# A change to a kernel

A Trainium2 kernel in Tile. Each change is traced through the code before it is run; then its result is given, and at the end why.

## The inputs

From the reference program:

~~~python
D_MODEL = 1024
BATCH = 1
SEQ = 2048
DEPTH = 1
DEC_BATCH = 8
DEC_SEQ = 8
PAST_LEN = 512
PAGE_SIZE = 128
N_META = 16
MIX_WIDTH = D_MODEL
ATTN_WIDTH = MIX_WIDTH // 2
LRU_WIDTH = MIX_WIDTH - ATTN_WIDTH
HEAD_DIM = 64
N_HEADS = ATTN_WIDTH // HEAD_DIM
LRU_BLOCKS = 8
LRU_BLOCK_W = LRU_WIDTH // LRU_BLOCKS
LRU_C = 8.0
CONV_WIDTH = 4
D_FF = 4 * D_MODEL
Q_BLOCK = 128
RMS_EPS = 1e-6
SB_BIAS_INIT = -6.0
kernel_name = "hymba_stickbreak_rglru_decode_step"
_drawn_inputs = setup_inputs
def setup_inputs(seed: int = 0) -> dict:
    key = jax.random.key(seed)
    ks = jax.random.split(key, 24)
    n_pages = PAST_LEN // PAGE_SIZE
    n_pool = (DEC_BATCH * n_pages * 5) // 4
    f32 = jnp.float32
    nrm = lambda k, s, sc: jax.random.normal(k, s, f32) * sc
    page_table = jax.random.permutation(ks[0], n_pool)[:DEC_BATCH * n_pages].reshape(DEC_BATCH, n_pages).astype(jnp.int32)
    u = jax.random.uniform(ks[1], (DEPTH, LRU_WIDTH), f32, 0.9, 0.999)
    s = u ** (1.0 / LRU_C)
    lru_lambda = jnp.log(s) - jnp.log1p(-s)
    return {
        'x_prompt': nrm(ks[2], (BATCH, SEQ, D_MODEL), 1.0),
        'x_sample': nrm(ks[3], (DEC_BATCH, DEC_SEQ, D_MODEL), 1.0),
        'cache_k': nrm(ks[4], (DEPTH, n_pool, PAGE_SIZE, N_HEADS, HEAD_DIM), 1.0),
        'cache_v': nrm(ks[5], (DEPTH, n_pool, PAGE_SIZE, N_HEADS, HEAD_DIM), 1.0),
        'state_h': nrm(ks[6], (DEPTH, DEC_BATCH, LRU_WIDTH), 0.5),
        'state_conv': nrm(ks[7], (DEPTH, DEC_BATCH, CONV_WIDTH - 1, LRU_WIDTH), 1.0),
        'page_table': page_table,
        'meta_tokens': nrm(ks[8], (N_META, D_MODEL), 1.0),
        'g_mix_pre': 1.0 + nrm(ks[9], (DEPTH, D_MODEL), 0.05),
        'g_mix_post': 1.0 + nrm(ks[10], (DEPTH, D_MODEL), 0.05),
        'g_mlp_pre': 1.0 + nrm(ks[11], (DEPTH, D_MODEL), 0.05),
        'g_mlp_post': 1.0 + nrm(ks[12], (DEPTH, D_MODEL), 0.05),
        'w_in': nrm(ks[13], (DEPTH, D_MODEL, 3 * ATTN_WIDTH + 2 * LRU_WIDTH), D_MODEL ** -0.5),
        'sb_bias': SB_BIAS_INIT + nrm(ks[23], (DEPTH, N_HEADS), 0.1),
        'conv_w': nrm(ks[14], (DEPTH, CONV_WIDTH, LRU_WIDTH), CONV_WIDTH ** -0.5),
        'conv_b': nrm(ks[15], (DEPTH, LRU_WIDTH), 0.01),
        'w_gate_a': nrm(ks[16], (DEPTH, LRU_BLOCKS, LRU_BLOCK_W, LRU_BLOCK_W), LRU_BLOCK_W ** -0.5),
        'b_gate_a': nrm(ks[17], (DEPTH, LRU_WIDTH), 0.1),
        'w_gate_x': nrm(ks[18], (DEPTH, LRU_BLOCKS, LRU_BLOCK_W, LRU_BLOCK_W), LRU_BLOCK_W ** -0.5),
        'b_gate_x': nrm(ks[19], (DEPTH, LRU_WIDTH), 0.1),
        'lru_lambda': lru_lambda,
        'w_out': nrm(ks[20], (DEPTH, MIX_WIDTH, D_MODEL), MIX_WIDTH ** -0.5),
        'w_up': nrm(ks[21], (DEPTH, D_MODEL, D_FF), D_MODEL ** -0.5),
        'w_down': nrm(ks[22], (DEPTH, D_FF, D_MODEL), D_FF ** -0.5),
    }
def setup_inputs(seed=0):
    import zlib
    import numpy as np
    out = dict(_drawn_inputs(seed))
    spreads = {}
    factors = {'sb_bias': 34.712, 'b_gate_a': 2.683, 'cache_k': 8.0, 'cache_v': 8.0}
    for name, (base, spread) in spreads.items():
        noise = np.random.default_rng([zlib.crc32(name.encode()), seed]).standard_normal(out[name].shape)
        drawn = base * np.exp(spread * noise) if base else spread * noise
        out[name] = __import__('jax').numpy.asarray(drawn.astype(out[name].dtype))
    for name, factor in factors.items():
        out[name] = (out[name] * factor).astype(out[name].dtype)
    return out
~~~

## The kernel

This version passes the check below. Parts that the changes do not touch are left out, as marked.

~~~python
import numpy as np
import concourse.bass as bass
import concourse.bacc as bacc
import concourse.tile as tile
from concourse import mybir
from concourse.bass_utils import run_bass_kernel_spmd
F32 = mybir.dt.float32
F32R = mybir.dt.float32r
BF16 = mybir.dt.bfloat16
I32 = mybir.dt.int32
AF = mybir.ActivationFunctionType
ALU = mybir.AluOpType
PSUM = bass.MemoryType.PSUM
P = 128
DM = 1024
KC = 8
NH = 8
HD = 64
NMETA = 16
SB = 512
DB = 8
DS = 8
NSAMP = DB * DS
NPAGE = 4
EPS = 1e-6
BIG = -float(2.0**100)
G0 = 1.5957691216057308
G1 = 0.07135481627159986
class Work:
    def __init__(self):
        self.now, self.debt, self.rate = 0.0, 0.0, 0.0
        self.side, self.cur, self.gen = [], None, None
# ... lines 33 to 48 left out
    def tick(self, c):
        self.now += c
        self.debt = min(self.debt + c * self.rate, 8.0)
        while self.debt > 0 and self.step():
            pass
    def burst(self, us):
        d = self.debt
        self.debt = us
        while self.debt > 0 and self.step():
            pass
        self.debt = d
# ... lines 60 to 66 left out
def _program(tc, I, O, NSB, NSC):
    nc = tc.nc
    pools = {"left": [], "right": []}
    work = Work()
# ... lines 71 to 81 left out
    def T(p, shape, dt, tag, bufs=1):
        uid[0] += 1
        return p.tile(shape, dt, name=f"{tag}_{uid[0]}", tag=tag, bufs=bufs)
    ps = pool("ps", space=PSUM)
    const = pool("const")
    wp = pool("wp")
    xp_ = pool("xp")
    att = pool("att", side="right")
# ... lines 90 to 98 left out
    for s in range(NSB):
        for ct in list(range(4, 8)) + list(range(8, 12)) + list(range(0, 4)):
            seq.append(I["w_in"][ct])
        for c in range(4):
            seq.append(I["w_in"][12 + c])
            seq.append(I["w_in"][16 + c])
    out_w = [I["w_out"][hf, kp] for hf in range(2) for kp in range(4)]
    seq += out_w
    for s in range(NSB):
        for sc in range(NSC):
            seq += [I["w_up"][sc * 8 + f] for f in range(8)]
            seq += [I["w_down"][sc, 0, kp] for kp in range(4)]
# ... lines 111 to 116 stand in the diff
            t = T(wp, [P, 1024], F32, "wraw", 2)
            nc.sync.dma_start(t, seq[n].rearrange("p a b -> p (a b)"))
            wraw[n] = t
    def w_split(n):
        if n < len(seq) and n not in wsp:
            w_load(n)
# ... lines 123 to 129 stand in the diff
        n = wpos[0]
        wpos[0] += 1
        w_split(n)
        w_load(n + 1)
        w_split(n + 1)
        w_load(n + 2)
        return wsp.pop(n)
    def gemm(ahi, alo, chunks, after_k=None):
        whi, wlo = (t.rearrange("p (k m) -> p k m", k=KC) for t in w_next())
        outs = []
        for ci, (a, b) in enumerate(chunks):
            acc = psD()
            o = acc[:, 0:b - a]
            for k in range(KC):
                nc.tensor.matmul(o, whi[:, k, :], ahi(k, a, b), start=(k == 0), stop=False)
                nc.tensor.matmul(o, whi[:, k, :], alo(k, a, b), start=False, stop=False)
                nc.tensor.matmul(o, wlo[:, k, :], ahi(k, a, b), start=False, stop=(k == KC - 1))
                if after_k is not None and ci == len(chunks) - 1:
                    after_k(k)
                if k in (2, 5, 7):
                    work.tick(0.64 * (b - a) / SB * (3 if k < 7 else 2))
            outs.append(o)
        return outs
    def gemm_nat(hi, lo, rows, sample, evac, after=None):
        accs = [psD() for _ in range(rows)]
# ... lines 155 to 161 stand in the diff
                    if j < rows:
                        h, l = hi(k, j), lo(k, j)
                        nc.tensor.matmul(accs[j], h, whi[:, kk, :], start=st, stop=False)
                        nc.tensor.matmul(accs[j], l, whi[:, kk, :], start=False, stop=False)
                        nc.tensor.matmul(accs[j], h, wlo[:, kk, :], start=False, stop=sp)
                    else:
                        h = sample(k)
                        nc.tensor.matmul(sacc, h, whi[:, kk, :], start=st, stop=False)
                        nc.tensor.matmul(sacc, h, wlo[:, kk, :], start=False, stop=sp)
                if kp == 3:
                    evac(j, accs[j] if j < rows else sacc)
                if after is not None:
                    after(kp, j)
                work.tick(1.28)
# ... lines 176 to 192 stand in the diff
    def xsrc(s, j):
        return I["x_prompt"][(4 * s + j) * P:(4 * s + j + 1) * P, :]
    xpool = [None]
    def x_load(src, rows):
        t = T(xpool[0], [P, DM], F32, "x", 2)
        nc.sync.dma_start(t[:rows], src)
        return t
    def xpose_k(ys, k, gT, hi, lo, extra=None):
        t = psT()
        for j, y in enumerate(ys):
            nc.tensor.transpose(t[:, j * P:(j + 1) * P], y[:, k * P:(k + 1) * P], ident)
        n = len(ys) * P
        nc.scalar.activation(hi[:, 0:n], t[:, 0:n], AF.Identity, scale=gT[:, k:k + 1])
        nc.vector.scalar_tensor_tensor(lo[:, 0:n], t[:, 0:n], gT[:, k:k + 1], hi[:, 0:n].bitcast(F32),
                                       op0=ALU.mult, op1=ALU.subtract)
        if extra is not None:
            y, rows, h2, l2 = extra
            t = psT()
            nc.tensor.transpose(t[:, 0:rows], y[:rows, k * P:(k + 1) * P], ident[:rows, :rows])
            nc.scalar.activation(h2, t[:, 0:rows], AF.Identity, scale=gT[:, k:k + 1])
# ... lines 213 to 224 stand in the diff
        st = {}
        def C(shape, dt, name):
            return T(const, shape, dt, name)
        def C1(shape, dt, name):
            return T(p1, shape, dt, name)
        gt = C([P, 2, KC], F32, "gT")
        nc.sync.dma_start(gt, I["gT"])
        st["g_pre"], st["g_mlp"] = gt[:, 0], gt[:, 1]
        identb = C([P, P], BF16, "identb")
        nc.gpsimd.tensor_copy(identb, ident)
        mk = T(p1, [P, P], F32, "spad", 2)
# ... lines 236 to 253 left out
        st.update(bias=bias, nbias=nbias, brow=brow, nbrow=nbrow)
# ... lines 255 to 297 left out
        c4 = C([P, 4], F32, "c4")
        nc.vector.scalar_tensor_tensor(c4, q, 2.0, m, op0=ALU.mult, op1=ALU.add)
        cm8 = C([P, 4], F32, "cm8")
        nc.vector.tensor_scalar(cm8, c4, -8.0, None, op0=ALU.mult)
        nc.vector.tensor_scalar(c4, c4, 4.0, None, op0=ALU.mult)
# ... lines 303 to 314 left out
    W = SB + NMETA + NSAMP
    def first_norms(p1, ahi, alo):
        tiles = [(0, NMETA, I["meta_tokens"])]
# ... lines 318 to 321 left out
        for i, (col, rows, src) in enumerate(tiles):
            xt = T(xp_, [P, DM], F32, "y", 4)
# ... lines 324 to 328 left out
            for b in range(2):
                t = psT()
                tv = t[:, 0:4 * rows].rearrange("p (k r) -> p k r", k=4)
# ... lines 332 to 336 left out
    def prep(s):
        ys = []
# ... lines 339 to 345 left out
    def inproj(s, p1, K, ahi, alo):
        N = SB + (NMETA + NSAMP if s == 0 else 0)
        NP = SB + (NMETA if s == 0 else 0)
        o0 = NMETA if s == 0 else 0
        pos0 = 0 if s == 0 else NMETA + SB * s
        chunks = [(0, 296), (296, 592)] if s == 0 else [(0, SB)]
        hi_ = lambda k, a, b: ahi[:, k, a:b]
        lo_ = lambda k, a, b: alo[:, k, a:b]
        def stage(nm, d, bufs=2):
            return T(p1, [P, W], d, nm, bufs)
        for c in range(4):
            outs = gemm(hi_, lo_, chunks)
            kf, hi, lo = stage("sf", F32), stage("sh", F32R), stage("sl", F32R, 1)
            for (a, b), o in zip(chunks, outs):
                nc.scalar.copy(kf[:, a:b], o)
            nc.sync.dma_start(O["k_prompt"][c * P:(c + 1) * P, pos0:pos0 + NP], kf[:, 0:NP])
            nc.scalar.copy(hi[:, 0:NP], kf[:, 0:NP])
            nc.vector.tensor_tensor(lo[:, 0:NP], kf[:, 0:NP], hi[:, 0:NP].bitcast(F32), op=ALU.subtract)
# ... lines 364 to 400 stand in the diff
                tv = t[0:NMETA, 0:P].rearrange("p (h d) -> p h d", h=2)
                vm = T(p1, [NMETA, 2, 2, HD], F32R, "vm", 2)
                nc.scalar.copy(vm[:, :, 0, :], tv)
                nc.vector.tensor_tensor(vm[:, :, 1, :], tv, vm[:, :, 0, :].bitcast(F32), op=ALU.subtract)
                nc.sync.dma_start(vmd[:, 2 * c:2 * c + 2], vm.rearrange("p h e d -> p h (e d)").bitcast(F32))
                t = psT()
                nc.tensor.transpose(t[0:NSAMP, 0:P], vf[:, NP:N], ident)
                nc.scalar.copy(K["vns"][:, c * P:(c + 1) * P], t[0:NSAMP, 0:P])
        held = None
        for c in range(4):
            outs = gemm(hi_, lo_, chunks)
            if held is not None:
                v_rest(*held)
            vf = stage("sf", F32)
            for (a, b), o in zip(chunks, outs):
                nc.scalar.copy(vf[:, a:b], o)
            nc.sync.dma_start(O["v_prompt"][c * P:(c + 1) * P, pos0:pos0 + NP], vf[:, 0:NP])
            if s == 0:
                nc.sync.dma_start(O["v_sample"][c * P:(c + 1) * P, :], vf[:, NP:N])
            held = (c, vf)
        for c in range(4):
            outs = gemm(hi_, lo_, chunks)
            if held is not None:
                v_rest(*held)
                held = None
            hi, lo = stage("sh", F32R), stage("sl", F32R, 1)
# ... lines 427 to 437 stand in the diff
                    src = outs[1][64 * hh:64 * hh + 64, a0:a0 + NSAMP].rearrange("p (t b q) -> p t b q", t=4, b=2)
                    for bb in range(2):
# ... lines 440 to 488 stand in the diff
            else:
                nc.gpsimd.tensor_copy(xp[:, 0:3], K["convc"][:, c, :])
            for (a, b), o in zip(chunks, outs):
# ... lines 492 to 498 stand in the diff
                                               op0=ALU.mult, op1=ALU.add)
            if s == 0:
                spad = T(p1, [P, DB, DS + 3], F32, "spad", 2)
                nc.gpsimd.tensor_copy(spad[:, :, 0:3], K["sconv"][:, c])
                nc.gpsimd.tensor_copy(spad[:, :, 3:3 + DS], xp[:, 3 + NP:3 + N].rearrange("p (b t) -> p b t", b=DB))
                nc.gpsimd.tensor_copy(K["csamp"][:, c], spad[:, :, DS:DS + 3])
                xs = xc[:, NP:N].rearrange("p (b t) -> p b t", b=DB)
                nc.vector.tensor_scalar(xs, spad[:, :, 0:DS], cw[:, c, 0:1], K["cb"][:, c:c + 1], op0=ALU.mult, op1=ALU.add)
                for j in range(1, 4):
                    nc.vector.scalar_tensor_tensor(xs, spad[:, :, j:j + DS], cw[:, c, j:j + 1], xs, op0=ALU.mult, op1=ALU.add)
            nxt = None
            if c == 2 and s + 1 < NSB:
                ys = prep(s + 1)
            if c == 3 and s + 1 < NSB:
                def nxt(k):
                    if k > 0:
                        xpose_k(ys, k - 1, K["g_pre"], ahi[:, k - 1], alo[:, k - 1])
            outs = gemm(hi_, lo_, chunks, after_k=nxt)
            if nxt is not None:
                nxt(KC)
            g = T(p1, [P, W], F32, "g")
# ... lines 520 to 533 stand in the diff
            nc.sync.dma_start(O["conv_prompt"], K["convc"])
        if s == 0:
            nc.sync.dma_start(O["h_sample"], K["hsamp"])
            nc.sync.dma_start(O["conv_sample"], K["csamp"])
    WB = 9
    def chain(S, n, bias, nbias, carry):
        beta = T(att, [P, 512], F32, "beta", WB)
        keep = T(att, [P, 512], F32, "keep", 2)
        pb = T(att, [P, 513], F32, "pb", 2)
        nc.scalar.activation(keep[:, 0:n], S, AF.Sigmoid, bias=nbias, scale=-0.125)
        nc.scalar.activation(beta[:, 0:n], S, AF.Sigmoid, bias=bias, scale=0.125)
        if carry is None:
            nc.gpsimd.memset(pb[:, n:n + 1], 1.0)
            init = 1.0
        else:
            nc.gpsimd.tensor_copy(pb[:, n:n + 1], carry)
            init = carry
        kr = keep[:, 0:n][:, ::-1]
        nc.vector.tensor_tensor_scan(pb[:, 0:n][:, ::-1], kr, kr, init, op0=ALU.mult, op1=ALU.bypass)
        cn = T(att, [P, 1], F32, "carry", 12)
        nc.gpsimd.tensor_copy(cn, pb[:, 0:1])
        nc.vector.tensor_tensor(beta[:, 0:n], beta[:, 0:n], pb[:, 1:n + 1], op=ALU.mult)
        return beta, cn
    def attn(s, K):
        live = {"w": 0, "kv": 0, "kvt": 0}
        tq, vq, heads = [], [], {}
        step = [0]
# ... lines 561 to 567 stand in the diff
                heads[h] = {"q": q, "kt": kt, "carry": [None] * 4, "out": None}
            return heads.get(h)
        kvs = {}
        def kv_load(n):
            if n < len(groups) and n not in kvs:
                h, g = groups[n]
                t = T(att, [P, 1024], F32R, "kv", 3)
                if g == 0:
# ... lines 576 to 590 stand in the diff
                nc.tensor.matmul(S[:, mask:mask + P], K["identb"], K["maskb"], start=False, stop=True)
            w, H["carry"][i] = chain(S[:, 0:n], n, K["bias"][:, h:h + 1], K["nbias"][:, h:h + 1], H["carry"][i])
            live["w"] += 1
            return w
        def emit_T(it):
            t = psT()
            kn, i0 = it["kn"], it["i0"]
            for (i, w, c0) in it["parts"]:
                nc.tensor.transpose(t[0:kn, i * P:(i + 1) * P], w[:, c0:c0 + kn], ident)
            cs = slice(i0 * P, 512)
            hi = T(att, [P, SB], F32R, "wth", 3)
            lo = T(att, [P, SB], F32R, "wtl", 3)
# ... lines 603 to 606 left out
            vq.append(it)
            return 0.6 * (4 - i0) / 4
        def emit_V(it):
            H, cs, kn = it["H"], it["cs"], it["kn"]
            if it["first"]:
                H["out"] = psO()
            nc.tensor.matmul(H["out"][:, cs], it["v"], it["hi"][0:kn, cs], start=it["first"], stop=False)
            nc.tensor.matmul(H["out"][:, cs], it["v"], it["lo"][0:kn, cs], start=False, stop=it["last"])
            if it["endg"]:
                live["kv"] -= 1
            if it["top"]:
                live["kvt"] -= 1
# ... lines 619 to 632 stand in the diff
                if g == s:
                    head(h + 1) if live["kvt"] < 3 else None
                while live["kv"] > 2:
                    yield None
                kv_load(n)
                kv_load(n + 1)
# ... lines 639 to 650 stand in the diff
                        yield None
                    wtop = logits(H, h, 3, H["kt"][:, 0:P], P, 0)
                    yield 0.6
                ws = []
# ... lines 655 to 661 stand in the diff
                    ws.append(logits(H, h, i, kap, m, mask))
                    if i < 3:
                        yield 1.25 * m / 512
                tl = []
                if g == s:
                    for j in range(3):
                        vap, c0, kn = vt[4 * s + j]
                        tl.append((vap, kn, j, [(i, ws[i], c0) for i in range(j, 4)]))
                    tl.append((H["kt"][:, P:2 * P], P, 3, [(3, wtop, 0)]))
                    vap, c0, kn = vt[4 * s - 1]
                    tl.append((vap, kn, 0, [(i, ws[i], c0) for i in range(4)]))
# ... lines 673 to 683 left out
        src = s_items()
# ... lines 685 to 703 left out
    def sample_attn(K, p1):
# ... lines 705 to 713 left out
        def weights(t_):
# ... lines 715 to 724 left out
            for bb in range(2):
                b = 2 * t_ + bb
                kts = [T(att, [P, 512], F32, "beta", WB) for _ in range(4)]
                for pp in range(2):
                    kp = page(ck, b, pp)
# ... lines 730 to 743 left out
            w, _ = chain(sp, 512, K["brow"], K["nbrow"], carry)
# ... lines 745 to 747 left out
        smix = T(p1, [P, 4, NSAMP], F32, "smix")
        def values(t_):
# ... lines 750 to 765 left out
            for bb in range(2):
                b = 2 * t_ + bb
                for pp in range(2):
                    vp = page(cv, b, pp)
                    yield 0.3, 0.0
                    for e in range(2):
                        for c in range(4):
                            cs = slice(32 * c + 16 * bb, 32 * c + 16 * bb + 16)
                            nc.tensor.matmul(o[:, cs], vp[:, e, c * P:(c + 1) * P], wt[:, 2 * pp + e, cs],
                                             start=False, stop=False)
                        yield 0.3, 0.5
            nc.tensor.matmul(o[:, 0:P], K["zb"], K["zb"], start=False, stop=True)
            ov = o[:, 0:P].rearrange("p (c b h q) -> p c b h q", c=4, b=2, h=2)
            for hh in range(2):
                r = slice(64 * hh, 64 * hh + 64)
                for bb in range(2):
                    b = 2 * t_ + bb
                    nc.scalar.copy(smix[r, :, b * DS:(b + 1) * DS], ov[r, :, bb, hh, :])
            yield 0.5, 0.0
        for t_ in range(4):
# ... lines 786 to 797 stand in the diff
            self.s, self.hi, self.lo, self.px, self.K, self.gB = s, hi, lo, px, K, gB
            self.last = s == NSB - 1
            self.rows = [P] * 4 + ([NSAMP] if self.last else [])
            self.ys, self.parts, self.acc = [None] * 5, [[] for _ in range(5)], None
            self.xl = None
        def x_in(self, j):
            return xsrc(self.s, j) if j < 4 else I["x_sample"]
        def x_mid(self, j):
            return x1d[self.s][P * j:P * j + P, :] if j < 4 else x1s[:, :]
        def x_out(self, j):
# ... lines 808 to 819 stand in the diff
            sm = (lambda k: self.hi[:, k, SB:SB + P]) if self.last else None
            return hi, lo, sm
        def fold(self, o):
            t = T(self.px, [NSAMP, 512], F32, "fold", 2)
            nc.scalar.copy(t, o[NSAMP:P, :])
            nc.vector.tensor_tensor(t, o[0:NSAMP, :], t, op=ALU.add)
            return t
        def out_proj(self):
            hi, lo, sm = self.blocks()
            for hf in range(2):
                cs = slice(512 * hf, 512 * hf + 512)
                def evac(j, o):
                    rows = self.rows[j]
                    if hf == 0:
                        self.ys[j] = T(xp_, [P, DM], F32, "y", 4) if j < 4 else T(self.px, [NSAMP, DM], F32, "ysm")
                    y = self.ys[j]
# ... lines 836 to 849 stand in the diff
                extra = (self.ys[4], NSAMP, self.hi[:, k, SB:SB + NSAMP], self.lo[:, k, SB:SB + NSAMP])
            xpose_k(self.ys[:4], k, self.K["g_mlp"], self.hi[:, k, :], self.lo[:, k, :], extra)
        def up(self, pu, pacc):
            N = SB + (NSAMP if self.last else 0)
            chunks = [(0, 288), (288, 576)] if self.last else [(0, SB)]
            self.us = []
            for f in range(8):
                outs = gemm(lambda k, a, b: self.hi[:, k, a:b], lambda k, a, b: self.lo[:, k, a:b], chunks)
                uf = T(pacc, [P, SB + NSAMP], F32, "uf", 2)[:, 0:N]
                uh = T(pu, [P, SB + (2 * NSAMP if self.last else 0)], F32R, "uh", 8)
                ul = T(pu, [P, SB], F32R, "ul", 8)
# ... lines 861 to 868 left out
        def down(self, sc, hf, pacc, after=None):
            us = self.us
            hi = lambda k, j: us[k][0][:, j * P:(j + 1) * P]
            lo = lambda k, j: us[k][1][:, j * P:(j + 1) * P]
            sm = (lambda k: us[k][0][:, SB:SB + P]) if self.last else None
            cs = slice(512 * hf, 512 * hf + 512)
            if sc == 0 and hf == 0:
                self.acc = [T(pacc, [P, DM], F32, "acc", 4) for _ in range(4)]
                if self.last:
                    self.acc.append(T(self.px, [NSAMP, DM], F32, "accs"))
                self.parts = [[] for _ in range(5)]
            def evac(j, o):
                rows = self.rows[j]
                src = o if j < 4 else self.fold(o)
                acc = self.acc[j]
                if sc == 0:
                    nc.scalar.copy(acc[:rows, cs], src)
                else:
                    nc.vector.tensor_tensor(acc[:rows, cs], src, acc[:rows, cs], op=ALU.add)
                if sc == NSC - 1:
                    self.parts[j].append(mean_sq(acc[:rows, cs], rows))
                    nc.gpsimd.tensor_tensor(acc[:rows, cs], acc[:rows, cs], self.gB[1][:rows, cs], op=ALU.mult)
                    if self.last and self.xl is None:
# ... lines 892 to 905 stand in the diff
    alo = T(p1, [P, KC, W], F32R, "alo")
    first_norms(p1, ahi, alo)
    K = consts(p1)
    work.side = [("s", ("kv", 0), lambda: sample_attn(K, p1))]
    for s in range(NSB):
        work.side.append((("a", s), ("kv", s), lambda s=s: attn(s, K)))
    for s in range(NSB):
        work.rate = RATE1 if s else 0.0
        fin = inproj(s, p1, K, ahi, alo)
        work.burst(4.0)
# ... lines 916 to 919 left out
    work.rate = RATE2
    pacc = xpool[0] = pool("pacc")
# ... lines 922 to 924 left out
    def group(s):
        if s == NSB - 1:
            for i in range(NSB):
                work.need(("a", i))
            close(att, "right")
            px = pool("last", side="right")
            hi = T(px, [P, KC, SB + 2 * NSAMP], F32R, "ahi3")
            lo = T(px, [P, KC, SB + NSAMP], F32R, "alo3")
        else:
            work.need(("a", s))
            px, hi, lo = None, act2[0], act2[1]
        return Group(s, hi, lo, px, K, gB)
    act2 = None
# ... lines 938 to 950 stand in the diff
        if pu is None or cur.last:
            if pu is not None:
                close(pu)
            pu = pool(f"pu{s}")
        for sc in range(NSC):
            cur.up(pu, pacc)
# ... lines 957 to 977 stand in the diff
    T_ = SB * NSB
    A["x_prompt"] = f["x_prompt"].reshape(T_, DM)
    A["x_sample"] = f["x_sample"].reshape(NSAMP, DM)
    A["meta_tokens"] = f["meta_tokens"]
    A["cache_k"] = f["cache_k"].reshape(-1, NH * HD)
    A["cache_v"] = f["cache_v"].reshape(-1, NH * HD)
    A["page_table"] = f["page_table"]
    for n in ("g_mix_pre", "g_mix_post", "g_mlp_post"):
        A[n] = f[n].reshape(DM)
    A["gT"] = np.ascontiguousarray(np.stack([f["g_mix_pre"].reshape(KC, P).T, f["g_mlp_pre"].reshape(KC, P).T], axis=1))
    A["sb_bias"] = f["sb_bias"].reshape(NH)
# ... lines 989 to 1006 left out
    ms = np.full((P, 4, NSAMP), BIG, np.float32)
# ... lines 1008 to 1022 left out
def unlayout(r, NSB=4):
# ... lines 1024 to 1039 left out
    I = {k: nc.dram_tensor("in_" + k, a.shape, mybir.dt.from_np(a.dtype), kind="ExternalInput").ap()
         for k, a in arrays.items()}
# ... lines 1042 to 1046 left out
~~~

## The check

Each version is built for the chip and then run in the instruction-level simulator with its race detector on. The run must end, and the outputs must be finite and agree with the reference within bounds. A version can fail by a data race, a semaphore race, a deadlock, NaN or inf, wrong values, a read of memory that it has not written, or a refusal by the build. The simulator fills memory that was never written with NaN and refuses most reads of bytes that still belong to an earlier tile. Tile gives a tile its slot at its first write; tiles of one tag take their slots in the order in which the code first writes them, while other ready work may be reordered; a deadlock over slots is found when the kernel is built.

## Change 1, to the kernel above

~~~diff
--- before.py
+++ after.py
@@ -111,6 +111,7 @@
             if sc == NSC - 1 and s + 1 < NSB:
                 seq += out_w
             seq += [I["w_down"][sc, 1, kp] for kp in range(4)]
+    pool_until = 20 * NSB
     wraw, wsp, wpos = {}, {}, [0]
     def w_load(n):
         if n < len(seq) and n not in wraw:
@@ -123,7 +124,10 @@
             r = wraw.pop(n)
             hi = T(wp, [P, 1024], F32R, "whi", 2)
             lo = T(wp, [P, 1024], F32R, "wlo", 2)
-            nc.scalar.copy(hi, r)
+            if n < pool_until:
+                nc.gpsimd.tensor_scalar(hi, r, 1.0, None, op0=ALU.mult)
+            else:
+                nc.scalar.copy(hi, r)
             nc.vector.tensor_tensor(lo, r, hi.bitcast(F32), op=ALU.subtract)
             wsp[n] = (hi, lo)
     def w_next():
@@ -155,7 +159,7 @@
         sacc = psO() if sample is not None else None
         for kp in range(4):
             whi, wlo = (t.rearrange("p (k m) -> p k m", k=2) for t in w_next())
-            for j in range(rows + (sacc is not None)):
+            for j in ([rows] if sacc is not None else []) + list(range(rows)):
                 for kk in range(2):
                     k = 2 * kp + kk
                     st, sp = k == 0, k == KC - 1
@@ -176,17 +180,17 @@
     nhalf = T(const, [P, 1], F32, "nhalf")
     nc.vector.memset(nhalf, -0.5)
     def rstd_of(parts, rows):
-        ms = T(xp_, [P, 1], F32, "ms", 6)
+        ms = T(xp_, [P, 1], F32, "ms", 7)
         if len(parts) == 1:
             nc.vector.tensor_scalar(ms[:rows], parts[0], EPS, None, op0=ALU.add)
         else:
             nc.vector.scalar_tensor_tensor(ms[:rows], parts[0], EPS, parts[1], op0=ALU.add, op1=ALU.add)
-        r = T(xp_, [P, 1], F32, "rstd", 6)
+        r = T(xp_, [P, 1], F32, "rstd", 7)
         nc.gpsimd.tensor_tensor(r[:rows], ms[:rows], nhalf[:rows], op=ALU.pow)
         return r
     def mean_sq(src, rows):
         junk = T(xp_, [P, DM], BF16, "junk", 1)
-        ss = T(xp_, [P, 1], F32, "ss", 12)
+        ss = T(xp_, [P, 1], F32, "ss", 20)
         w = src.shape[-1]
         nc.scalar.activation(junk[:rows, 0:w], src, AF.Square, scale=1.0 / 32.0, accum_out=ss[:rows])
         return ss[:rows]
@@ -213,12 +217,12 @@
             nc.vector.scalar_tensor_tensor(l2, t[:, 0:rows], gT[:, k:k + 1], h2.bitcast(F32),
                                            op0=ALU.mult, op1=ALU.subtract)
     dt = tc.dram_tile
-    qd = [dt([NH, P, 2, SB], F32, name=f"qd{s}") for s in range(NSB)]
-    kvd = [dt([NH, P, 784], F32, name="kvd0")] + [dt([NH, P, 4, 256], F32, name=f"kvd{s}") for s in range(1, NSB)]
+    qd = [dt([NH, HD, 2, SB], F32, name=f"qd{s}") for s in range(NSB)]
+    kvd = [dt([NH, P, 784 if s == 0 else 768], F32, name=f"kvd{s}") for s in range(NSB)]
     ktop = [dt([NH, P, 256], F32, name=f"ktop{s}") for s in range(NSB)]
-    md = [dt([2, P, KC, SB], F32, name=f"md{s}") for s in range(NSB)]
+    md = [dt([P, KC, SB], F32, name=f"md{s}") for s in range(NSB)]
     vmd = dt([NMETA, NH, P], F32, name="vmd")
-    msd = dt([2, P, KC, NSAMP], F32, name="msd")
+    msd = dt([P, KC, NSAMP], F32, name="msd")
     x1d = [dt([4 * P, DM], F32, name=f"x1d{s}") for s in range(NSB)]
     x1s = dt([NSAMP, DM], F32, name="x1s")
     def consts(p1):
@@ -364,37 +368,23 @@
             if s == 0:
                 nc.sync.dma_start(O["k_sample"][c * P:(c + 1) * P, :], kf[:, NP:N])
                 nc.gpsimd.tensor_copy(K["kns"][:, c, :], kf[:, NP:N])
-            for hh in range(2):
-                h = 2 * c + hh
-                for half_, t in ((0, hi), (1, lo)):
-                    r = slice(64 * half_, 64 * half_ + 64)
-                    src = t[64 * hh:64 * hh + 64, :].bitcast(F32)
-                    last = src[:, o0 + 384:o0 + 512]
-                    if s == 0:
-                        nc.sync.dma_start(kvd[0][h, r, 0:400], src[:, 0:400])
-                    else:
-                        nc.sync.dma_start(kvd[s][h, r, 1:4, 0:P], src[:, 0:384].rearrange("p (t k) -> p t k", t=3))
-                    nc.sync.dma_start(ktop[s][h, r, 0:P], last)
-                    if s + 1 < NSB:
-                        nc.sync.dma_start(kvd[s + 1][h, r, 0, 0:P], last)
+            KW = 400 if s == 0 else 384
+            for e, t in ((0, hi), (1, lo)):
+                r = slice(64 * e, 64 * e + 64)
+                nc.sync.dma_start(kvd[s][2 * c:2 * c + 2, r, 0:KW], t[:, 0:KW].bitcast(F32))
+                nc.sync.dma_start(ktop[s][2 * c:2 * c + 2, r, 0:P], t[:, o0 + 384:o0 + 512].bitcast(F32))
         def v_rest(c, vf):
             t = psT()
             for j in range(4):
                 nc.tensor.transpose(t[:, j * P:(j + 1) * P], vf[:, o0 + j * P:o0 + (j + 1) * P], ident)
-            st = T(p1, [P, 4, 2, 2, HD], F32R, "vst", 2)
-            tv = t.rearrange("p (j h d) -> p j h d", j=4, h=2)
+            st = T(p1, [P, 2, 4, 2, HD], F32R, "vst", 2)
+            tv = t.rearrange("p (j h d) -> p h j d", j=4, h=2)
             nc.scalar.copy(st[:, :, :, 0, :], tv)
             nc.vector.tensor_tensor(st[:, :, :, 1, :], tv, st[:, :, :, 0, :].bitcast(F32), op=ALU.subtract)
-            for hh in range(2):
-                h = 2 * c + hh
-                src = st[:, :, hh].rearrange("p j e d -> p j (e d)").bitcast(F32)
-                if s == 0:
-                    nc.sync.dma_start(kvd[0][h, :, 400:784].rearrange("p (j d) -> p j d", j=3), src[:, 0:3])
-                else:
-                    nc.sync.dma_start(kvd[s][h, :, 1:4, P:2 * P], src[:, 0:3])
-                nc.sync.dma_start(ktop[s][h, :, P:2 * P], src[:, 3])
-                if s + 1 < NSB:
-                    nc.sync.dma_start(kvd[s + 1][h, :, 0, P:2 * P], src[:, 3])
+            V0 = 400 if s == 0 else 384
+            st = st.rearrange("p h j e d -> p h (j e d)").bitcast(F32)
+            nc.sync.dma_start(kvd[s][2 * c:2 * c + 2, :, V0:V0 + 384].rearrange("h p d -> p h d"), st[:, :, 0:384])
+            nc.sync.dma_start(ktop[s][2 * c:2 * c + 2, :, P:2 * P].rearrange("h p d -> p h d"), st[:, :, 384:512])
             if s == 0:
                 t = psT()
                 nc.tensor.transpose(t[0:NMETA, 0:P], vf[:, 0:NMETA], ident)
@@ -427,11 +417,8 @@
             for (a, b), o in zip(chunks, outs):
                 nc.scalar.copy(hi[:, a:b], o)
                 nc.vector.tensor_tensor(lo[:, a:b], o, hi[:, a:b].bitcast(F32), op=ALU.subtract)
-            for hh in range(2):
-                for e, t in ((0, hi), (1, lo)):
-                    src = t[64 * hh:64 * hh + 64, o0:o0 + SB].bitcast(F32)
-                    for dup in range(2):
-                        nc.sync.dma_start(qd[s][2 * c + hh, 64 * dup:64 * dup + 64, e, :], src)
+            for e, t in ((0, hi), (1, lo)):
+                nc.sync.dma_start(qd[s][2 * c:2 * c + 2, :, e, :].rearrange("h p n -> (h p) n"), t[:, o0:o0 + SB].bitcast(F32))
             if s == 0:
                 a0 = NP - chunks[1][0]
                 for hh in range(2):
@@ -440,49 +427,54 @@
                         e0 = 16 * bb + 8 * hh
                         nc.scalar.copy(K["Qz"][64 * hh:64 * hh + 64, c, :, bb, e0:e0 + 8], src[:, :, bb, :])
         work.ready.add(("kv", s))
-        def lru(c, xc, gt):
-            r = T(p1, [P, W], F32, "r")[:, 0:N]
-            ii = T(p1, [P, W], F32, "ii")[:, 0:N]
+        rs, iis, gts = [], [], []
+        def gates(c, xc):
+            r = T(p1, [P, W], F32, "r", 2)[:, 0:N]
+            ii = T(p1, [P, W], F32, "ii", 2)[:, 0:N]
             for gi, dst, bv in ((1, ii, "bx"), (0, r, "ba")):
                 for (a, b) in chunks:
                     o = psD()
                     nc.tensor.matmul(o[:, 0:b - a], K["gw"][:, gi, c, :], xc[:, a:b], start=True, stop=True)
                     nc.scalar.activation(dst[:, a:b], o[:, 0:b - a], AF.Sigmoid, bias=K[bv][:, c:c + 1])
-            a_ = T(p1, [P, W], F32, "a")[:, 0:N]
-            b_ = T(p1, [P, W], F32, "g")[:, 0:N]
-            nc.scalar.activation(b_, r, AF.Tanh, scale=K["c4"][:, c:c + 1])
-            nc.scalar.activation(a_, r, AF.Exp, scale=K["cm8"][:, c:c + 1])
-            nc.scalar.activation(b_, b_, AF.Sqrt)
-            nc.vector.scalar_tensor_tensor(b_, a_, 1.0, b_, op0=ALU.add, op1=ALU.mult)
             nc.gpsimd.tensor_tensor(ii, ii, xc[:, 0:N], op=ALU.mult)
-            nc.vector.tensor_tensor(b_, b_, ii, op=ALU.mult)
-            if s == 0:
-                av = a_[:, NP:N].rearrange("p (b t) -> p b t", b=DB)
-                bv = b_[:, NP:N].rearrange("p (b t) -> p b t", b=DB)
-                tm = T(p1, [P, DB], F32, "tm", 2)
-                nc.gpsimd.tensor_tensor(tm, av[:, :, 0], K["h0"][:, c], op=ALU.mult)
-                nc.gpsimd.tensor_tensor(bv[:, :, 0], bv[:, :, 0], tm, op=ALU.add)
-                nc.gpsimd.memset(av[:, :, 0], 0.0)
-            hs = r
-            nc.vector.tensor_tensor_scan(hs, a_, b_, 0.0 if s == 0 else K["hcar"][:, c:c + 1], op0=ALU.mult, op1=ALU.add)
-            nc.gpsimd.tensor_copy(K["hcar"][:, c:c + 1], hs[:, NP - 1:NP])
-            if s == 0:
-                nc.gpsimd.tensor_copy(K["hsamp"][:, c], hs[:, NP:N].rearrange("p (b t) -> p b t", b=DB)[:, :, DS - 1])
-            nc.vector.tensor_tensor(gt, hs, gt, op=ALU.mult)
-            hi, lo = stage("sh", F32R), stage("sl", F32R, 1)
-            nc.scalar.copy(hi[:, o0:N], gt[:, o0:N])
-            nc.vector.tensor_tensor(lo[:, o0:N], gt[:, o0:N], hi[:, o0:N].bitcast(F32), op=ALU.subtract)
-            for e, t in ((0, hi), (1, lo)):
-                nc.sync.dma_start(md[s][e, :, 4 + c, :], t[:, o0:o0 + SB].bitcast(F32))
+            rs.append(r)
+            iis.append(ii)
+            work.tick(1.5)
+        def recur(cs):
+            bs = {c: T(p1, [P, W], F32, "b", 2)[:, 0:N] for c in cs}
+            for c in cs:
+                nc.scalar.activation(bs[c], rs[c], AF.Tanh, scale=K["c4"][:, c:c + 1])
+                nc.scalar.activation(rs[c], rs[c], AF.Exp, scale=K["cm8"][:, c:c + 1])
+            for c in cs:
+                nc.scalar.activation(bs[c], bs[c], AF.Sqrt)
+            for c in cs:
+                a_, b_, hs, gt = rs[c], bs[c], iis[c], gts[c]
+                nc.vector.scalar_tensor_tensor(b_, a_, 1.0, b_, op0=ALU.add, op1=ALU.mult)
+                nc.vector.tensor_tensor(b_, b_, iis[c], op=ALU.mult)
                 if s == 0:
-                    nc.sync.dma_start(msd[e, :, 4 + c, :], t[:, NP:N].bitcast(F32))
-            work.tick(1.5)
+                    av = a_[:, NP:N].rearrange("p (b t) -> p b t", b=DB)
+                    bv = b_[:, NP:N].rearrange("p (b t) -> p b t", b=DB)
+                    tm = T(p1, [P, DB], F32, "tm", 2)
+                    nc.gpsimd.tensor_tensor(tm, av[:, :, 0], K["h0"][:, c], op=ALU.mult)
+                    nc.gpsimd.tensor_tensor(bv[:, :, 0], bv[:, :, 0], tm, op=ALU.add)
+                    nc.gpsimd.memset(av[:, :, 0], 0.0)
+                nc.vector.tensor_tensor_scan(hs, a_, b_, 0.0 if s == 0 else K["hcar"][:, c:c + 1],
+                                             op0=ALU.mult, op1=ALU.add)
+                nc.gpsimd.tensor_copy(K["hcar"][:, c:c + 1], hs[:, NP - 1:NP])
+                if s == 0:
+                    nc.gpsimd.tensor_copy(K["hsamp"][:, c], hs[:, NP:N].rearrange("p (b t) -> p b t", b=DB)[:, :, DS - 1])
+                nc.gpsimd.tensor_tensor(gt, hs, gt, op=ALU.mult)
+                nc.sync.dma_start(md[s][:, 4 + c, :], gt[:, o0:o0 + SB])
+                if s == 0:
+                    nc.sync.dma_start(msd[:, 4 + c, :], gt[:, NP:N])
         held = None
         ys = None
         for c in range(4):
             outs = gemm(hi_, lo_, chunks)
             if held is not None:
-                lru(*held)
+                gates(*held)
+            if c == 2:
+                recur((0, 1))
             xp = T(p1, [P, 3 + W], F32, "xp")
             if s == 0:
                 nc.gpsimd.memset(xp[:, 0:3], 0.0)
@@ -492,7 +484,7 @@
                 nc.scalar.copy(xp[:, 3 + a:3 + b], o)
             nc.gpsimd.tensor_copy(K["convc"][:, c, :], xp[:, NP:NP + 3])
             cw = K["cw"]
-            xc = T(p1, [P, W], F32, "xc", 2)
+            xc = T(p1, [P, W], F32, "xc", 1)
             nc.vector.tensor_scalar(xc[:, 0:NP], xp[:, 0:NP], cw[:, c, 0:1], K["cb"][:, c:c + 1], op0=ALU.mult, op1=ALU.add)
             for j in range(1, 4):
                 nc.vector.scalar_tensor_tensor(xc[:, 0:NP], xp[:, j:j + NP], cw[:, c, j:j + 1], xc[:, 0:NP],
@@ -520,14 +512,18 @@
             for (a, b), o in zip(chunks, outs):
                 nc.scalar.copy(g[:, a:b], o)
             g = g[:, 0:N]
-            gt = T(p1, [P, W], F32, "gt")[:, 0:N]
+            gt = T(p1, [P, W], F32, "gt", 2)[:, 0:N]
             nc.gpsimd.tensor_tensor(gt, g, g, op=ALU.mult)
             nc.gpsimd.tensor_scalar(gt, gt, G1, G0, op0=ALU.mult, op1=ALU.add)
             nc.gpsimd.tensor_tensor(gt, gt, g, op=ALU.mult)
             nc.scalar.activation(gt, gt, AF.Sigmoid)
             nc.gpsimd.tensor_tensor(gt, gt, g, op=ALU.mult)
-            held = (c, xc, gt)
-        return lambda: lru(*held)
+            gts.append(gt)
+            held = (c, xc)
+        def finish():
+            gates(*held)
+            recur((2, 3))
+        return finish
     def lru_outputs(s, K):
         if s == NSB - 1:
             nc.sync.dma_start(O["h_prompt"], K["hcar"])
@@ -561,7 +557,8 @@
         def head(h):
             if h < NH and h not in heads:
                 q = T(att, [P, 2, SB], F32R, "q", 2)
-                nc.gpsimd.dma_start(q, qd[s][h])
+                nc.gpsimd.dma_start(q.rearrange("p e n -> p (e n)"),
+                                    qd[s][h].rearrange("p e n -> p (e n)").unsqueeze(0).to_broadcast([2, HD, 2 * SB]))
                 kt = T(att, [P, 256], F32R, "kvt", 3)
                 nc.gpsimd.dma_start(kt, ktop[s][h])
                 live["kvt"] += 1
@@ -576,15 +573,15 @@
                     nc.gpsimd.dma_start(t[:, 0:784], kvd[0][h])
                     nc.gpsimd.dma_start(t[0:NMETA, 784:784 + P], vmd[:, h])
                 else:
-                    nc.gpsimd.dma_start(t, kvd[g][h].rearrange("p t k -> p (t k)"))
+                    tv = t.rearrange("p (e k) -> p e k", e=2)
+                    nc.gpsimd.dma_start(tv[:, :, 0:P], ktop[g - 1][h].rearrange("p (e k) -> p e k", e=2))
+                    nc.gpsimd.dma_start(tv[:, :, P:512], kvd[g][h].rearrange("p (e k) -> p e k", e=2))
                 kvs[n] = t
                 live["kv"] += 1
         groups = [(h, g) for h in range(NH) for g in range(s, -1, -1)]
         def logits(H, h, i, kap, n, mask):
             S = psT()
             o = S[:, 0:n]
-            if len(kap.shape) == 3:
-                o = o.rearrange("p (t k) -> p t k", k=P)
             for e in range(2):
                 nc.tensor.matmul(o, H["q"][:, e, i * P:(i + 1) * P], kap, start=(e == 0), stop=(e == 1 and mask is None))
             if mask is not None:
@@ -619,14 +616,9 @@
             if it["last"]:
                 out, h = H["out"], it["h"]
                 of = T(att, [P, SB], F32, "keep", 2)[0:64]
-                oo = T(att, [P, SB], F32R, "pb", 2)
-                oh, ol = oo[0:64], oo[64:128]
                 nc.scalar.copy(of, out[64:128, :])
                 nc.vector.tensor_tensor(of, out[0:64, :], of, op=ALU.add)
-                nc.scalar.copy(oh, of)
-                nc.vector.tensor_tensor(ol, of, oh.bitcast(F32), op=ALU.subtract)
-                for e, t in ((0, oh), (1, ol)):
-                    nc.sync.dma_start(md[s][e, 64 * (h % 2):64 * (h % 2) + 64, h // 2, :], t.bitcast(F32))
+                nc.sync.dma_start(md[s][64 * (h % 2):64 * (h % 2) + 64, h // 2, :], of)
         def s_items():
             for n, (h, g) in enumerate(groups):
                 H = head(h)
@@ -639,12 +631,10 @@
                 head(h)
                 kvt = kvs.pop(n)
                 if g == 0:
-                    k4 = None
                     vt = {j: (kvt[:, 400 + P * j:528 + P * j], NMETA + P * j, P) for j in range(3)}
                     vt[-1] = (kvt[0:NMETA, 784:784 + P], 0, NMETA)
                 else:
-                    k4 = kvt.rearrange("p (t k) -> p t k", t=4)
-                    vt = {4 * g - 1 + j: (k4[:, j, P:2 * P], P * j, P) for j in range(4)}
+                    vt = {4 * g - 1 + j: (kvt[:, 512 + P * j:640 + P * j], P * j, P) for j in range(4)}
                 wtop = None
                 if g == s:
                     while live["w"] >= WB:
@@ -655,7 +645,7 @@
                 for i in range(4):
                     nt = (min(i, 2) + 2) if g == s else 4
                     m = nt * P - (P - NMETA if g == 0 else 0)
-                    kap = kvt[:, 0:m] if g == 0 else k4[:, 0:nt, 0:P]
+                    kap = kvt[:, 0:m]
                     mask = m - P if (g == s and i < 3) else None
                     while live["w"] >= WB:
                         yield None
@@ -786,12 +776,7 @@
             yield from weights(t_)
             yield 1.0, 0.0
             yield from values(t_)
-        sm = T(p1, [P, 2, 4, NSAMP], F32R, "smhl")
-        smh, sml = sm[:, 0], sm[:, 1]
-        nc.scalar.copy(smh, smix)
-        nc.vector.tensor_tensor(sml, smix, smh.bitcast(F32), op=ALU.subtract)
-        for e, t in ((0, smh), (1, sml)):
-            nc.sync.dma_start(msd[e, :, 0:4, :], t.bitcast(F32))
+        nc.sync.dma_start(msd[:, 0:4, :], smix)
         yield 1.0, 0.0
     class Group:
         def __init__(self, s, hi, lo, px, K, gB):
@@ -808,12 +793,21 @@
             r = (4 * self.s + j) * P
             return O["y_prompt"][r:r + P, :] if j < 4 else O["y_sample"]
         def load(self):
-            for k in range(KC):
-                nc.gpsimd.dma_start(self.hi[:, k, 0:SB], md[self.s][0, :, k, :])
-                nc.gpsimd.dma_start(self.lo[:, k, 0:SB], md[self.s][1, :, k, :])
-                if self.last:
-                    nc.gpsimd.dma_start(self.hi[:, k, SB:SB + NSAMP], msd[0, :, k, :])
-                    nc.gpsimd.dma_start(self.hi[:, k, SB + NSAMP:SB + 2 * NSAMP], msd[1, :, k, :])
+            parts = [(md[self.s][:, k:k + 2, :], [P, 2, SB], self.hi[:, k:k + 2, 0:SB], self.lo[:, k:k + 2, 0:SB])
+                     for k in range(0, KC, 2)]
+            if self.last:
+                parts.append((msd, [P, KC, NSAMP], self.hi[:, :, SB:SB + NSAMP], self.hi[:, :, SB + NSAMP:SB + 2 * NSAMP]))
+            flying = []
+            for src, shape, hi, lo in parts + [(None,) * 4] * 2:
+                if len(flying) == 2 or (src is None and flying):
+                    t, h, l = flying.pop(0)
+                    nc.scalar.copy(h, t)
+                    nc.vector.tensor_tensor(l, t, h.bitcast(F32), op=ALU.subtract)
+                if src is not None:
+                    t = T(xpool[0], shape, F32, "x", 2)
+                    nc.sync.dma_start(t, src)
+                    flying.append((t, hi, lo))
+                yield
         def blocks(self):
             hi = lambda k, j: self.hi[:, k, j * P:(j + 1) * P]
             lo = lambda k, j: self.lo[:, k, j * P:(j + 1) * P]
@@ -836,14 +830,15 @@
                     src = o if j < 4 else self.fold(o)
                     self.parts[j].append(mean_sq(src, rows))
                     nc.vector.tensor_tensor(y[:rows, cs], src, self.gB[0][:rows, cs], op=ALU.mult)
-                    if hf == 1:
-                        xt = x_load(self.x_in(j), rows)
-                        r = rstd_of(self.parts[j], rows)
-                        nc.vector.scalar_tensor_tensor(xt[:rows], y[:rows], r[:rows], xt[:rows], op0=ALU.mult, op1=ALU.add)
-                        nc.sync.dma_start(self.x_mid(j), xt[:rows])
-                        r = rstd_of([mean_sq(xt[:rows, :], rows)], rows)
-                        nc.vector.tensor_scalar(y[:rows], xt[:rows], r[:rows], None, op0=ALU.mult)
                 gemm_nat(hi, lo, 4, sm, evac)
+            for j in ([4] if self.last else []) + list(range(4)):
+                rows, y = self.rows[j], self.ys[j]
+                xt = x_load(self.x_in(j), rows)
+                r = rstd_of(self.parts[j], rows)
+                nc.vector.scalar_tensor_tensor(xt[:rows], y[:rows], r[:rows], xt[:rows], op0=ALU.mult, op1=ALU.add)
+                nc.sync.dma_start(self.x_mid(j), xt[:rows])
+                r = rstd_of([mean_sq(xt[:rows, :], rows)], rows)
+                nc.vector.tensor_scalar(y[:rows], xt[:rows], r[:rows], None, op0=ALU.mult)
         def xpose(self, k):
             extra = None
             if self.last:
@@ -892,14 +887,20 @@
                         self.xl = T(self.px, [P, 5, DM], F32, "ahi3")
                         for i, n in enumerate(self.rows):
                             nc.sync.dma_start(self.xl[:n, i, :], self.x_mid(i))
-                    if hf == 1:
-                        xt = self.xl[:, j, :] if self.last else x_load(self.x_mid(j), rows)
-                        r = rstd_of(self.parts[j], rows)
-                        for q in ((0, 512), (512, DM)) if self.last else ((0, DM),):
-                            nc.vector.scalar_tensor_tensor(xt[:rows, q[0]:q[1]], acc[:rows, q[0]:q[1]], r[:rows],
-                                                           xt[:rows, q[0]:q[1]], op0=ALU.mult, op1=ALU.add)
-                        nc.sync.dma_start(self.x_out(j), xt[:rows])
+                    if hf == 1 and self.last:
+                        finish(j)
+            def finish(j):
+                rows, acc = self.rows[j], self.acc[j]
+                xt = self.xl[:, j, :] if self.last else x_load(self.x_mid(j), rows)
+                r = rstd_of(self.parts[j], rows)
+                for q in ((0, 512), (512, DM)) if self.last else ((0, DM),):
+                    nc.vector.scalar_tensor_tensor(xt[:rows, q[0]:q[1]], acc[:rows, q[0]:q[1]], r[:rows],
+                                                   xt[:rows, q[0]:q[1]], op0=ALU.mult, op1=ALU.add)
+                nc.sync.dma_start(self.x_out(j), xt[:rows])
             gemm_nat(hi, lo, 4, sm, evac, after)
+            if sc == NSC - 1 and hf == 1 and not self.last:
+                for j in range(4):
+                    finish(j)
     w_load(0)
     p1 = pool("p1")
     ahi = T(p1, [P, KC, W], F32R, "ahi")
@@ -938,13 +939,13 @@
     if NSB > 1:
         act2 = [T(pacc, [P, KC, SB], F32R, n) for n in ("ahi2", "alo2")]
     cur = group(0)
-    cur.load()
-    work.burst(12.0)
+    for _ in cur.load():
+        work.burst(3.0)
     cur.out_proj()
-    work.burst(25.0)
+    work.burst(BURST)
     for k in range(KC):
         cur.xpose(k)
-        work.burst(1.0)
+        work.burst(0.5)
     pu = None
     for s in range(NSB):
         nxt = None
@@ -957,21 +958,24 @@
             end = sc == NSC - 1
             if end and s + 1 < NSB:
                 nxt = group(s + 1)
-                nxt.load()
-            cur.down(sc, 0, pacc)
+                ld = nxt.load()
+                def during(kp, j, ld=ld):
+                    if kp == 0 and j < 2 or (4 * kp + j) % 2 == 1:
+                        next(ld, None)
+            cur.down(sc, 0, pacc, during if nxt is not None else None)
             if nxt is not None:
                 nxt.out_proj()
             after = None
             if nxt is not None:
                 def after(kp, j, nxt=nxt):
-                    if kp >= 2:
-                        nxt.xpose(4 * (kp - 2) + j)
+                    for k in {(2, 2): (0,), (2, 3): (1,), (3, 0): (2,), (3, 1): (3,), (3, 2): (4, 5), (3, 3): (6, 7)}.get((kp, j), ()):
+                        nxt.xpose(k)
             cur.down(sc, 1, pacc, after)
         cur = nxt
     for side in ("right", "left"):
         while pools[side]:
             close(pools[side][-1][0], side)
-RATE1, RATE2 = 0.6, 0.46
+RATE1, RATE2, BURST = 0.4, 0.55, 12.0
 def layout(inputs, NSB=4, NSC=4):
     f = {k: np.ascontiguousarray(v) for k, v in inputs.items()}
     A = {}
~~~

### Trace

1. Hunks in order:
- `pool_until`, `w_split`: `whi` is written on GpSimd for n < 80.
- `gemm_nat`: the sample block `sacc` goes first.
- `ms`/`rstd` 6→7, `ss` 12→20.
- `qd`, `kvd`, `md`, `msd` reshaped; `md`/`msd` hold plain fp32.
- K stores: two DMAs per half, `KW` 400/384.
- `v_rest`: `vst` head-major, two stores.
- Q store: 64 rows per head.
- `lru` split into `gates`/`recur`; `r`, `ii`, `b` 2 slots each.
- `xc` 2→1, `gt` 1→2, `finish`.
- `head`: broadcast load. `kv_load`: `ktop[g-1]` plus `kvd[g]`.
- `logits`, `vt`, `kap` flat; `of` and `smix` stored directly.
- `load` becomes a generator on tag `x`.
- Tails of `out_proj` and `down` deferred; `during`, `after`, rates.

2. `w_split`. Each s appends 12 + 8 = 20 weights, so `20 * NSB` = 80 covers exactly the in-projection. `r` and `hi` are SBUF, so GpSimd touches no PSUM. `lo = r - hi.bitcast(F32)` is formed from whatever `hi` holds. Whether GpSimd may write float32r, and whether it rounds, the Trainium skill does not say. Does `whi` (2 slots) cycle? Split n+1 needs the slot of n-1, whose matmuls are all written before `w_next()` is called for n. No later instruction holds it.

3. K stores. For s=0, NP=528: `hi[:, 0:NP]` is written, and the reads are 0:400 and `o0+384:o0+512` = 400:528. For s≥1 they are 0:384 and 384:512 of 512. The destination `[2, 64, KW]` walks head, then row, so partitions 0..63 go to head 2c and 64..127 to head 2c+1, as before. e=0,1 fill rows 0:64 and 64:128. Source `[128, KW]` and destination differ in shape but agree in count and order; the builder's rule on this is not among the printed lines.

4. V stores. `st` as `p h (j e d)` is 4·2·64 = 512 wide. Columns 0:384 go to `V0:V0+384`, which is 400:784 or 384:768 and fills `kvd` to its declared width. Columns 384:512 fill `ktop[..., P:2P]`. The copy view `[h, j, d]` has three free dims, all inside a partition row.

5. `kv_load`, g=2. `tv[:, 0, 0:128]` = `ktop[1]` K, `tv[:, 0, 128:512]` = `kvd[2]` 0:384, `tv[:, 1, 0:128]` = `ktop[1]` V, `tv[:, 1, 128:512]` = `kvd[2]` 384:768. K is thus flat in 0:512 and V block j starts at 512+128j; j=3 gives 896:1024. `vt` key `4g-1+j` keeps `c0 = P*j`. For g=s, nt = 2,3,4,4 gives m = 256..512 and, for i < 3, `mask = m - P`, the same blocks as `k4[:, 0:nt, 0:P]`. `ktop[g-1]` is written in `inproj(g-1)`, before `("kv", s)` is added. All 1024 columns have a writer.

6. Q. In `qd[s][2c:2c+2, :, e, :]` the p stride is 1024 and the h stride 64·1024, so `(h p)` merges. The load repeats a `[64, 1024]` source twice into 128 partitions. The Trainium skill, "DMA: Bandwidth & Descriptors", allows a repeating source, warns that a leading broadcast of 2 confines the DMA to two engines (speed only), and requires GpSimd for a float32r destination, which this load uses. The shape mismatch of step 3 recurs.

7. LRU slots, by trip.
- c=0: xc0, gt0.
- c=1: `gates(0)` writes ii0, r0 and reads xc0 for the last time; then xc1 takes the single slot; gt1.
- c=2: `gates(1)`, then `recur((0, 1))` finds `rs`, `iis`, `gts` with two entries; b0, b1 take both slots; the `md` stores free gt0, gt1 before gt2.
- c=3: `gates(2)` reuses freed slots; gt3.
- `finish`: `gates(3)`, `recur((2, 3))`.
No tag exceeds its count. The call of `fin` sits in lines 916 to 919, which are left out.

8. Aliasing in `recur`. `Tanh` reads `rs[c]` before `Exp` overwrites it. `b_ * iis[c]` is written before the scan stores into `hs = iis[c]`; the scan inputs `a_`, `b_` are other tiles. `gt = hs * gt` on GpSimd is all SBUF, with Tile placing the waits. `gt[:, 16:528]` and `gt[:, 528:592]` lie inside N=592. The math equals the old `lru`.

9. `md`/`msd` writers. `of` fills rows `64*(h%2)`, column `h//2` = 0..3 over eight heads; `recur` fills 4..7. `smix` fills `msd[:, 0:4]`, `recur` at s=0 fills 4..7. `group` calls `work.need(("a", s))` before `load` runs. The removed `oo` tile only lowers pressure on `pb`.

10. Is the generator drained before `out_proj`? Four parts take 6 steps: load0, load1, pop0+load2, pop1+load3, pop2, pop3. Five parts take 7. `during` fires at kp=0 for j=0,1,3 and at kp=1..3 for j=1,3, which is 9 calls, at least 7. The pop precedes the new `T(..., "x", 2)`, so two tiles at most are live, and `down(sc, 0)` calls no `x_load`. The tiles are 1024 and 512 floats, within `[P, DM]`. `nxt.hi` may alias `cur.hi` through `act2`; the last `cur.up` is written earlier, which gives Tile the write-after-read edge. For the last group, `hi[:, :, 512:640]` gets both sample halves, which is the range `sm` reads.

11. `ss` peak. `cur.parts` holds 4 after `down(3, 0)`; the last `out_proj` adds 10 and one transient, giving 15. That exceeds 12 and fits 20. In `down(3, 1)` the count is 8, or 10 for the last group. `ms` and `rstd` are consumed at once.

12. Sample first. `sacc` starts with `start=st` at k=0 in its own `psO()` tile, apart from `accs`. `evac(4)` comes first at kp=3: `ys[4]` and `acc[4]` exist by then, and the `xl` loads read `x_mid`, written in that group's `out_proj`. `finish` is defined before `gemm_nat` is called.

13. `after` covers k = 0..7 once each, after `nxt.out_proj()` has normalised every `y`. The deferred `finish(j)` reads `acc[j]` and two `parts`, both complete, before the next `down` asks for the four `acc` slots.

14. Space in `p1`. W tiles go from 7 (`r`, `ii`, `a`, `g`, 2 `xc`, `gt`) to 10 (2 `r`, 2 `ii`, 2 `b`, `g`, `xc`, 2 `gt`): +3·2368 = 7104 B. `smhl` frees 2048 B, and ten small slots are added in `xp_`. Net growth is about 5 KiB per partition. The total cannot be formed, since `consts` and `sample_attn` are partly left out.

15. Weighing. No printed line gives a slot cycle, an unwritten read or a wrong index. What stays open is all at build time: the 5 KiB growth, the float32r write from GpSimd and the DMAs with unequal shapes. A refusal there would be met first, but none follows from the printed lines. The riskiest new access is `out_proj` reading `nxt.hi`/`nxt.lo` filled by the generator; the condition `kp == 0 and j < 2 or (4 * kp + j) % 2 == 1` closes it with 9 calls against 7 steps. The forecast is a pass, with refusal by the build as the main alternative.

Verdict before the run: it passes the check (chance of passing: 57 in 100).

### Result

The version passed the check.

## Why change 1 passed

A near version deadlocked:

~~~text
DeadlockException: Deadlock detected!
Tile x_5472_23021 (needed by I-23022, InstDMACopy from kernel.py::202) is waiting for a slot of tag 'x' of pool 'pacc' (bufs=2); all of that tag's slots are held by x_5458_22989, x_5465_23005.
Tile ss_5462_22998 (needed by I-22999, InstActivation from kernel.py::195) is waiting for a slot of tag 'ss' of pool 'xp' (bufs=12); all of that tag's slots are held by ss_5390_22620, ss_5392_22631, ss_5394_22642, ss_5396_22653, ss_5420_22789, ss_5423_22800, ss_5426_22811, ss_5429_22822, ss_5451_22956, ss_5453_22966, ss_5455_22976, ss_5457_22986.
[cut]
~~~

From that version to this one:

~~~diff
--- before.py
+++ after.py
@@ -181,15 +181,15 @@
     nc.vector.memset(nhalf, -0.5)
     def rstd_of(parts, rows):
-        ms = T(xp_, [P, 1], F32, "ms", 6)
+        ms = T(xp_, [P, 1], F32, "ms", 7)
         if len(parts) == 1:
             nc.vector.tensor_scalar(ms[:rows], parts[0], EPS, None, op0=ALU.add)
         else:
             nc.vector.scalar_tensor_tensor(ms[:rows], parts[0], EPS, parts[1], op0=ALU.add, op1=ALU.add)
-        r = T(xp_, [P, 1], F32, "rstd", 6)
+        r = T(xp_, [P, 1], F32, "rstd", 7)
         nc.gpsimd.tensor_tensor(r[:rows], ms[:rows], nhalf[:rows], op=ALU.pow)
         return r
     def mean_sq(src, rows):
         junk = T(xp_, [P, DM], BF16, "junk", 1)
-        ss = T(xp_, [P, 1], F32, "ss", 12)
+        ss = T(xp_, [P, 1], F32, "ss", 20)
         w = src.shape[-1]
         nc.scalar.activation(junk[:rows, 0:w], src, AF.Square, scale=1.0 / 32.0, accum_out=ss[:rows])
~~~

The tightest place is tag `ss` in the last group's `out_proj`, kept right by `T(xp_, [P, 1], F32, "ss", 20)`. The rule comes from the check's statement and the message: a tile holds its slot until its reader runs, and tiles of one tag are first written in code order.

The change moves `rstd_of(self.parts[j], rows)` out of `evac` to after both halves. Live sums reach 4 (`cur.parts`) + 5 + 5 = 14. The tail begins with j=4, frees the two sample sums, then `mean_sq(xt[:rows, :], rows)` needs a 13th slot beside 12 holders.

The message shows those 12 in three fours: `ss_5390`..`ss_5396`, `ss_5420`..`ss_5429`, `ss_5451`..`ss_5457`. The waiter `ss_5462` follows `x_5458`, likely the sample block. The holders are freed only by later `ms` tiles, and these queue behind the `ms` that reads `ss_5462`. `x_5472` waits as a consequence: neither `x_5458` nor `x_5465` can finish.

The starting kernel also had 12 slots, but `if hf == 1` inside `evac` consumed each pair at once, for a peak of 4 + 5 + 1 = 10.

The `ms` and `rstd` change from 6 to 7 is likely not what cures it, and the printed part of the message names neither tag; `ss` at 20 alone is not run.

On a chip. No chip run of this version is shown, and a pass in the simulator leaves that open.

The trace in hindsight. Step 11 decided it, with two false counts. The first is "adds 10 and one transient, giving 15". `rstd_of` frees two sums before the transient, so the peak is 14 and the transient is the 13th; both exceed 12 and fit 20. The second is "10 for the last group" in `down(3, 1)`: there `if hf == 1 and self.last` calls `finish(j)` inside `evac`, which consumes each pair at once, so the peak is 5 + 1 = 6; this does not change the verdict. The step also missed the ordering of `ms` tiles that closes the cycle. Step 15 ranked the generator riskiest (9 calls, 7 steps, both right), while the near run broke on `ss`.

Steps 7 (`fin`), 12 (`psO`) and 14 (space total) rested on left-out lines. The pass settles, for build and simulator only, the space growth, the GpSimd float32r write and the DMAs with unequal shapes.

To carry over. When a change moves the reader of a small tagged tile out of the loop that produces it, recount that tag's live tiles against `bufs` at each new allocation, including tiles still held by the overlapping group and the extra block of the last trip. Check also whether the readers that free slots write a tag whose order puts them behind the waiting tile.
